# A change to a kernel

A Trainium2 kernel in raw Bass. Each change is traced through the code before it is run; then its result is given, and at the end why.

## The inputs

From the reference program:

~~~python
D_MODEL = 1024
BATCH = 1
SEQ = 256
DEPTH = 2
GRID_W = 64
CTX_LEN = 256
EPS = 1e-6
N_HEADS = 8
HEAD_DIM = 64
V_DIM = 2 * HEAD_DIM
QK_W = N_HEADS * 2 * HEAD_DIM
ATTN_W = N_HEADS * V_DIM
ROPE_HALF = HEAD_DIM // 2
ROPE_BASE = 10000.0
Q_BLOCK = 128
POOL_SIZES = (2, 4, 8, 16)
N_POOL_GROUPS = 4
POOL_W = D_MODEL
POOL_G = POOL_W // N_POOL_GROUPS
CONV_W = D_MODEL
CONV_K = 3
N_BRANCH = 3
N_MOD = 6
N_KEYS = 128
N_EXPERTS = N_KEYS * N_KEYS
PEER_HEADS = 8
PEER_TOPK = 16
PEER_QDIM = 256
PEER_HALF = PEER_QDIM // 2
PEER_CHUNK = 128
Q_OFF = 0
K_OFF = Q_OFF + QK_W
V_OFF = K_OFF + QK_W
POOL_OFF = V_OFF + ATTN_W
CIN_OFF = POOL_OFF + POOL_W
CB_OFF = CIN_OFF + CONV_W
CC_OFF = CB_OFF + CONV_W
GATE_OFF = CC_OFF + CONV_W
IN_W = GATE_OFF + N_BRANCH * D_MODEL
PLE_DIM = 256
MIX_WIDTH = D_MODEL
RET_HEAD_DIM = 128
RET_HEADS = (MIX_WIDTH // 2) // RET_HEAD_DIM
RET_WIDTH = RET_HEADS * RET_HEAD_DIM
MOBA_HEAD_DIM = 128
MOBA_WIDTH = MOBA_HEADS * MOBA_HEAD_DIM
def setup_inputs(seed=0):
    out = dict(first_inputs(seed))
    for name, value in second_inputs(seed + 1).items():
        if name != "x":
            out[name + "_2"] = value
    return out
def setup_inputs(seed=0):
    import zlib
    import numpy as np
    out = dict(_drawn_inputs(seed))
    spreads = {}
    factors = {'q_norm_g': 5.734,
     'k_norm_g': 5.631,
     'lam_vecs': 2.861,
     'attn_norm_g': 4.069,
     'pool_scale': 3.441,
     'norm_g_2': 2.954,
     'ret_norm_g_2': 6.261,
     'q_norm_g_2': 8.0,
     'k_norm_g_2': 8.0,
     'ple_norm_g_2': 15.82}
    for name, (base, spread) in spreads.items():
        noise = np.random.default_rng([zlib.crc32(name.encode()), seed]).standard_normal(out[name].shape)
        drawn = base * np.exp(spread * noise) if base else spread * noise
        out[name] = __import__('jax').numpy.asarray(drawn.astype(out[name].dtype))
    for name, factor in factors.items():
        out[name] = (out[name] * factor).astype(out[name].dtype)
    return out
~~~

## The kernel

This version passes the check below. Parts that the changes do not touch are left out, as marked.

~~~python
import itertools
import math
from contextlib import ExitStack
import numpy as np
import concourse.bass as bass
from concourse import mybir
F32 = mybir.dt.float32
U32 = mybir.dt.uint32
ALU = mybir.AluOpType
ACT = mybir.ActivationFunctionType
AX_X = mybir.AxisListType.X
P = 128
BANK = 512
D = 1024
KC = D // P
SEQ = 256
NT = 2
N_HEADS, HEAD_DIM = 8, 64
# ... lines 19 to 23 left out
PEER_HEADS, TOPK = 8, 16
STEPS = 2 * PEER_HEADS
RING, LAG = 16, 2
RING_BESIDE = 10
TAKEN, TAKEN_FROM = 4, 430
EARLY = (0, 1, 2)
# ... lines 30 to 35 stand in the diff
WIDER_FROM = 440
RET_HEADS = 4
AHEAD_GATES, AHEAD_BLOCKS = 4, 6
# ... lines 39 to 49 left out
class Signal:
    def __init__(self, sem, counts, step):
        self.sem, self.counts, self.step, self.n = sem, counts, step, 0
    def inc(self, ins, *key):
        self.n += self.step
        ins.then_inc(self.sem, self.step)
        if key:
            self.counts.put(key, self.n)
        return self.n
class Lane:
# ... lines 60 to 65 left out
    def inc(self, ins, *key):
        self.last = self.ops.inc(ins, *key)
    def until(self, signal, value):
        if self.passed.get(signal, 0) < value:
            self.e.wait_ge(signal.sem, value)
            self.passed[signal] = value
    def wait_ge(self, of, *key):
        signal = of.ops if isinstance(of, Lane) else of
        self.until(signal, signal.counts.at(key))
# ... lines 75 to 79 left out
    def mark(self, *key):
        self.ops.counts.put(key, max(self.ops.n, 1))
# ... lines 82 to 86 left out
        for first, last, program in sides:
# ... lines 88 to 91 left out
    for slot in main:
# ... lines 93 to 96 left out
class Kernel:
    def __init__(self, nc, ctx, counts, dram):
        self.nc, self.d, self.counts = nc, dram, counts
        def signal(name, step):
            return Signal(ctx.enter_context(nc.semaphore(name)), counts, step)
        self.pe = Lane("pe", nc.tensor, signal("pe_ops", 1))
        self.act = Lane("act", nc.scalar, signal("act_ops", 1))
        self.dve = Lane("dve", nc.vector, signal("dve_ops", 1))
        self.pool = Lane("pool", nc.gpsimd, signal("pool_ops", 1))
        self.sp = Lane("sp", nc.sync, signal("sp_ops", 1))
        self.engines = (self.pe, self.act, self.dve, self.pool)
        self.w_in = [signal(f"weights_landed{s}", 16) for s in range(4)]
        self.row_in = [signal(f"row_landed{s}", 16) for s in range(6)]
        self.start_in = signal("start_landed", 16)
        self.ctx_in = signal("ctx_landed", 16)
        self.c_in = signal("c_landed", 16)
        self.bmod_in = signal("b_mod_landed", 16)
        self.gain_in = signal("gain_landed", 16)
        self.lam_in = signal("lam_landed", 16)
        self.taps_in = signal("taps_landed", 16)
        self.band_in = signal("band_landed", 16)
# ... lines 118 to 123 stand in the diff
        self.mods_out = [signal(f"mods_stored{g}", 16) for g in range(3)]
        self.proj_out = signal("proj_stored", 16)
        self.conv_out_sem = signal("conv_stored", 16)
        self.gate_in = [signal(f"gate_rows_landed{c}", 16) for c in range(2)]
        self.gathered = [signal(f"gathered{s}", 16) for s in range(RING)]
        self.w_release, self.mod_slot = [None] * 4, {}
# ... lines 130 to 138 left out
        self.merged = sb("merged", 4, D)
# ... lines 140 to 143 left out
        self.tmp = sb("tmp", 4, BANK)
        self.ident = sb("ident", P)
        self.rope = sb("rope", 2, 4, 32)
        self.small = sb("small", 640)
        self.tmp2 = sb("tmp2", 4, BANK)
        self.mrow = sb("mrow", BANK)
        self.smallu = sb("smallu", 96, dt=U32)
        self.ps = ctx.enter_context(nc.psum_tensor("ps", [P, 8, BANK], F32))
        self.minus_half = self.small[:, 0:1]
# ... lines 153 to 158 stand in the diff
        return self.big[:, tile, 3 * D:4 * D]
    def end(self, lane, stage):
        lane.mark("end", stage, lane.name)
# ... lines 162 to 164 left out
    def load_w(self, sp, s, parts, release, *key):
        if self.w_release[s]:
            sp.wait_ge(self.pe, *self.w_release[s])
        for dst, src in parts[:-1]:
            self.w_in[s].inc(sp.e.dma_start(dst, src))
        self.w_in[s].inc(sp.e.dma_start(*parts[-1]), "w", *key)
        self.w_release[s] = release
    def wk(self, s, kc=KC):
        return self.w[s][:, 0:kc * BANK].rearrange("p (k n) -> p k n", k=kc)
    def load_row(self, sp, i, row, *key, dst=None):
        n = row.shape[-1]
        dst = self.bc[:, i, 0:n] if dst is None else dst
        self.row_in[i].inc(sp.e.dma_start(dst, row.broadcast_to((P, n))), "row", *key)
    def linear_load(self, sp, name, c, source, kc=KC, last=0):
        self.load_w(sp, c % 2, [(self.wk(c % 2, kc), source(c))], (name, "mm", c, last), name, c)
    def linear_sp(self, sp, name, chunks, source, kc=KC, last=0):
        for c in range(chunks):
            self.linear_load(sp, name, c, source, kc, last)
    def linear_pe(self, pe, name, lhs, tiles, chunks, out, kc=KC, rows=P, flip=0, guard=None, beside=None):
        nb = len(tiles)
        for c in range(chunks):
            s = c % 2
            pe.wait_ge(self.w_in[s], "w", name, c)
            for i, tile in enumerate(tiles):
                b = (c + flip) % 2 * nb + i
# ... lines 190 to 193 left out
                for k in range(kc):
                    ins = pe.e.matmul(self.ps[0:rows, b, :], lhs(k, tile), self.wk(s, kc)[:, k, :], start=k == 0, stop=k == kc - 1)
# ... lines 196 to 230 left out
    def norm_dve(self, dve, name, tiles, dst, slots, modulated):
# ... lines 232 to 244 left out
        for i, tile in enumerate(tiles):
# ... lines 246 to 252 left out
        dve.mark(name, "normed")
# ... lines 254 to 263 left out
        dve.inc(dve.x.scalar_tensor_tensor(out=gain, in0=scale, scalar=1.0, in1=gain, op0=ALU.add, op1=ALU.mult))
# ... lines 265 to 271 left out
    def expert_norm_dve(self, dve, name, tile):
# ... lines 273 to 277 left out
        dve.inc(dve.x.scalar_tensor_tensor(out=out, in0=self.h[:, tile, :], scalar=s, in1=gain, op0=ALU.mult, op1=ALU.mult))
        dve.inc(dve.x.tensor_tensor(out, out, shift, ALU.add), name, "normed", tile)
        if tile:
            dve.mark(name, "normed")
    def start_sp(self, sp):
        d = self.d
        self.mods_start_sp(sp)
        self.mod_load(sp, 0, 0)
        self.mod_load(sp, 1, 1)
# ... lines 287 to 289 left out
        self.mod_load(sp, 2, 2)
        self.mod_load(sp, 3, 3)
    def start_pool(self, pool):
        pool.inc(pool.e.iota(self.smallu[:, 64:80], pattern=[[1, TOPK]], base=0, channel_multiplier=0), "iota")
# ... lines 294 to 299 stand in the diff
    def mod_place(self, n):
        return slice((1 + n % 3) * P, (2 + n % 3) * P)
    def mods_start_sp(self, sp):
        self.c_in.inc(sp.e.dma_start(self.small[:, 32:48].rearrange("p (k s) -> p k s", s=2), self.d["c_cols"]), "c")
        self.bmod_in.inc(sp.e.dma_start(self.ident[:, :], self.d["ident"]))
        self.bmod_in.inc(sp.e.dma_start(self.small[:, 416:432], self.d["norm1_cols"]))
        self.bmod_in.inc(sp.e.dma_start(self.mrow[0:96, 0:P], self.d["b_mod"].rearrange("l (c n) -> (l c) n", n=P)), "b_mod")
# ... lines 307 to 312 stand in the diff
                sp.wait_ge(self.mods_out[(12 * l + c) % 3], "mods", 12 * l + c)
# ... lines 314 to 330 stand in the diff
        picked = self.ident[0:98, :].rearrange("p (g s) -> p g s", g=4)[:, :, 0:2]
        pe.wait_ge(self.act, "mod copied", n)
        ins = pe.e.matmul(self.ps[:, 6 + n % 2, P:P + 8], self.mrow[0:98, self.mod_place(n)], picked, start=True, stop=True)
        pe.inc(ins, "mod turned", n)
    def mod_out_act(self, act, n):
        l, c, at = n // 12, n % 12, self.mod_place(n)
        act.wait_ge(self.pe, "mod", n)
        if n >= 3:
            if (n - 3) % 12 < 4:
                act.wait_ge(self.pe, "mod turned", n - 3)
            else:
                act.wait_ge(self.mods_out[n % 3], "mods", n - 3)
        act.inc(act.e.copy(self.mrow[0:98, at], self.ps[0:98, 6 + n % 2, 0:P]), "mod copied", n)
        if 0 < c < 4:
            self.mod_column_act(act, n - 1)
        elif c >= 4:
            act.wait_ge(act, "mod copied", n)
            for g in range(4):
                stored = act.e.dma_start(self.d["mods"][l][:, c * BANK + g * P:c * BANK + (g + 1) * P], self.mrow[32 * g:32 * g + 2, at])
                self.mods_out[n % 3].inc(stored, *(("mods", n) if g == 3 else ()))
    def mod_column_act(self, act, n):
        first = 32 * (n // 12) + 8 * (n % 12)
        act.wait_ge(self.pe, "mod turned", n)
        act.inc(act.e.copy(self.mcol[:, first:first + 8], self.ps[:, 6 + n % 2, P:P + 8]), "mod column", n)
    def mod_columns_dve(self, dve, l):
        scale = self.mcol[:, 32 * l + 16:32 * l + 32].rearrange("p (k s) -> p k s", s=2)
        gain = self.small[:, 416 + 8 * l:424 + 8 * l].unsqueeze(2).broadcast_to((P, KC, 2))
        dve.wait_ge(self.bmod_in, "b_mod")
        dve.wait_ge(self.act, "mod column", 12 * l + 3)
        dve.inc(dve.x.scalar_tensor_tensor(out=scale, in0=scale, scalar=1.0, in1=gain, op0=ALU.add, op1=ALU.mult), "mod gain", l)
    def rstd_dve(self, dve, name, tiles, dst):
        n = len(tiles)
# ... lines 363 to 366 left out
        for i, tile in enumerate(tiles):
            dve.inc(dve.x.tensor_scalar(dst(i), self.h[:, tile, :], self.small[:, 8 + i:9 + i], None, ALU.mult), name, "scaled", i)
    def modulated_pe(self, pe, name, src, n):
        for k in range(KC):
            for t in range(n):
                if not k:
                    pe.wait_ge(self.dve, name, "scaled", t)
                ins = pe.e.transpose(self.ps[:, k, t * P:(t + 1) * P], src(t)[:, k * P:(k + 1) * P], self.ident[:, :])
            pe.inc(ins, name, "turn", k)
    def modulated(self, lane, name, l, streams, dst):
        for k in range(lane is self.dve, KC, 2):
            lane.wait_ge(self.pe, name, "turn", k)
            lane.wait_ge(self.dve, "mod gain", l)
# ... lines 380 to 414 left out
    def first_modulated(self, lane, stream, ks):
        for k in ks:
# ... lines 417 to 419 left out
            lane.wait_ge(self.dve, "mod gain", 0)
# ... lines 421 to 440 left out
    def mod_dve(self, dve):
        cT, sg = self.small[:, 32:48], self.small[:, 64:80]
# ... lines 443 to 449 left out
    def norm_rope_dve(self, dve, l, tile, scratch):
# ... lines 451 to 459 left out
        dve.inc(dve.x.tensor_tensor(qk, qk, ss.unsqueeze(2).broadcast_to((P, 32, 64)), ALU.mult))
        gg = g.rearrange("p (a d) -> p a d", a=2).unsqueeze(2).broadcast_to((P, 2, 16, 64))
        dve.inc(dve.x.tensor_tensor(qk4, qk4, gg, ALU.mult))
        self.rotate_dve(dve, qk, self.rope[:, 0, tile, :], self.rope[:, 1, tile, :], 32, 32, sq)
    def k_norm_dve(self, dve, l, tile, scratch):
# ... lines 465 to 471 left out
        dve.inc(dve.x.tensor_tensor(k, k, ss.unsqueeze(2).broadcast_to((P, 16, 64)), ALU.mult))
        dve.inc(dve.x.tensor_tensor(k, k, self.small[:, 192:256].unsqueeze(1).broadcast_to((P, 16, 64)), ALU.mult))
# ... lines 474 to 478 left out
    def norm_rope_pool(self, pool, l, tile):
# ... lines 480 to 482 left out
        pool.inc(pool.e.tensor_tensor(ss, ss, self.minus_half.broadcast_to((P, n)), ALU.pow), "rope", l, tile, "rstd")
    def rotate_dve(self, dve, x, cos, sin, segs, half, scratch):
        x1, x2 = x[:, :, 0:half], x[:, :, half:2 * half]
        c = cos.unsqueeze(1).broadcast_to((P, segs, half))
        s = sin.unsqueeze(1).broadcast_to((P, segs, half))
# ... lines 488 to 496 left out
    def columns(self, name, l, c):
        return self.d[name][l, c].rearrange("p (k n) -> p k n", n=BANK)
    def w_cols(self, l, first):
# ... lines 500 to 512 stand in the diff
        return 2 if tile < 2 else 4
    def conv_sp(self, sp, l, beside):
        self.taps_in.inc(sp.e.dma_start(self.small[:, 288:312].rearrange("p (k t) -> p k t", t=3), self.d["conv_w"][l]), "taps", l)
        for c in range(KC):
            s = c % 2
            view = self.w[s][:, 0:3 * D].rearrange("p (k g n) -> p k g n", k=KC, g=3)
# ... lines 519 to 524 stand in the diff
            view = self.w[s][:, 0:3 * D].rearrange("p (k g n) -> p k g n", k=KC, g=3)
            pe.wait_ge(self.w_in[s], "w", "conv", l, c)
            if c > 1:
                pe.wait_ge(self.dve, "conv", l, "out", c - 2)
            for g in (2, 0, 1):
                for k in range(KC):
                    ins = pe.e.matmul(self.ps[:, 3 * s + g, 0:n], view[:, k, g, :], self.xT[:, k, 0:n], start=k == 0, stop=k == KC - 1)
                pe.inc(ins, "conv", l, "mm", c, g)
            beside(c)
    def conv_act(self, act, l, n, beside):
        for c in range(KC):
            s = c % 2
            act.wait_ge(self.pe, "conv", l, "mm", c, 2)
            if c > 1:
                act.wait_ge(self.dve, "conv", l, "out", c - 2)
            act.inc(act.e.copy(self.tmp2[:, s, 0:n], self.ps[:, 3 * s + 2, 0:n]), "conv", l, "c gate", c)
            beside(c)
    def conv_dve(self, dve, l, streams):
# ... lines 543 to 548 left out
        for c in range(KC):
# ... lines 550 to 553 left out
            dve.wait_ge(self.act, "conv", l, "c gate", c)
            dve.wait_ge(self.pe, "conv", l, "mm", c, 1)
# ... lines 556 to 559 left out
            dve.inc(dve.x.tensor_tensor(self.bb[:, c * BANK:c * BANK + n], self.tmp2[:, 2 + s, 0:n], self.ps[:, 3 * s + 1, 0:n], ALU.mult),
                    "conv", l, "out", c)
            if c % 2:
                self.heads_norm_dve(dve, l, c // 2, self.tmp)
    def gated_sp(self, sp, l, branch, product, beside=None):
        name = ("gated", l, branch)
        n = 2
        for c in range(2):
            s = 0 if product == "conv" else c
            self.load_w(sp, s, [(self.wk(s), self.w_cols(l, GATE_OFF + branch * D + c * BANK))], (name, "gate", c, n - 1), name, "gate", c)
            if beside:
                beside(2 * c)
            if product == "conv":
                self.load_w(sp, 1, [(self.wk(1), self.columns("conv_out_w", l, c))], (name, "product", c, n - 1), name, "product", c)
            if beside:
                beside(2 * c + 1)
        if product == "pool":
            self.load_w(sp, 2, [(self.pool_w(), self.d["pool_w"][l].rearrange("p (g k n) -> p g k n", g=4, k=2))],
                        (name, "product", 1, n - 1), name, "product", 0)
# ... lines 579 to 582 left out
    def gated_pe(self, pe, l, branch, tiles, product, beside=None):
        name, n = ("gated", l, branch), len(tiles)
        for c in range(2):
            s = 0 if product == "conv" else c
            pe.wait_ge(self.w_in[s], "w", name, "gate", c)
# ... lines 588 to 596 left out
            for i, tile in enumerate(tiles):
# ... lines 598 to 601 left out
                if product == "conv":
                    pe.wait_ge(self.w_in[1], "w", name, "product", c)
# ... lines 604 to 607 left out
                else:
                    pe.wait_ge(self.w_in[2], "w", name, "product", 0)
# ... lines 610 to 618 left out
    def gated_act(self, act, l, branch, tiles, product, beside=None):
# ... lines 620 to 630 left out
    def gated_dve(self, dve, l, branch, tiles, product, first, scale_row=None, beside=None):
# ... lines 632 to 656 left out
    def pool_pe(self, pe, l, streams, project):
        tiles = list(range(2 * streams))
# ... lines 659 to 671 left out
    def pool_act(self, act, l, streams, project):
        tiles = list(range(2 * streams))
# ... lines 674 to 704 left out
    def att_pe(self, pe, l):
        units, key = self.att_units(), ("att", l)
        nu, total = len(units), len(units) * N_HEADS // 2
# ... lines 708 to 754 left out
    def att_act(self, act, l):
        units, key = self.att_units(), ("att", l)
        nu, total = len(units), len(units) * N_HEADS // 2
# ... lines 758 to 794 left out
    def att_dve(self, dve, l):
        units = self.att_units()
        nu = len(units)
        bank = lambda n: 2 * ((n + 2) % 4)
# ... lines 799 to 809 left out
        key, total = ("att", l), len(units) * N_HEADS // 2
# ... lines 811 to 846 left out
    def att_norm_pool(self, pool, l):
        ss = self.small[:, 256:264]
        for tile in range(2):
            pool.wait_ge(self.dve, "att norm", l, tile, "mean")
            pool.inc(pool.e.tensor_tensor(ss, ss, self.minus_half.broadcast_to((P, 8)), ALU.pow), "att norm", l, tile, "rstd")
    def residual_sp(self, sp, name, weight, l, last):
        self.linear_sp(sp, name, 2, lambda c: self.columns(weight, l, c), last=last)
    def tile_squares_act(self, act, name, tile):
        junk = self.tmp[:, 0:2, :].rearrange("p a b -> p (a b)")
# ... lines 856 to 874 left out
    def tile_turn_pe(self, pe, name, tile):
        for half in range(2):
            for j in range(4):
                k = 4 * half + j
                ins = pe.e.transpose(self.ps[:, 4 + 2 * tile + half, j * P:(j + 1) * P], self.norm_row(name, tile)[:, k * P:(k + 1) * P], self.ident[:, :])
# ... lines 880 to 885 left out
    def tile_product_pe(self, pe, name, c, tile):
        pe.wait_ge(self.w_in[c % 2], "w", name, c)
        for k in range(KC):
            ins = pe.e.matmul(self.ps[:, 2 * tile + c % 2, :], self.lhs(k, tile), self.wk(c % 2)[:, k, :], start=k == 0, stop=k == KC - 1)
# ... lines 890 to 892 left out
    def layer0_sp(self, sp):
        self.linear_load(sp, "q0", 0, lambda c: self.w_cols(0, c * BANK), last=1)
        self.ctx_in.inc(sp.e.dma_start(self.h[:, 2:4, :], self.d["ctx"].rearrange("b (t p) d -> p (b t) d", p=P)), "ctx rows")
# ... lines 896 to 911 stand in the diff
        self.pool_scale_sp(sp, 0)
        self.gated_sp(sp, 0, 1, "pool")
        self.after(sp, "pooled0")
        self.att_sp(sp, 0)
        self.mix_sp(sp, 0)
    def mix_sp(self, sp, l):
        self.gated_sp(sp, l, 0, None)
        self.first_q_in.inc(sp.e.dma_start(self.first_w(), self.columns("peer_wq", l, 0)[:, :, 0:2 * P]), "first wq", l)
        self.after(sp, ("att", l))
        self.mods_stored(sp, l, range(2, 6))
        self.load_row(sp, 0, self.mod_row(l, 0)(2), "gate2", l, 0)
# ... lines 923 to 928 stand in the diff
        return self.big[:, 1, 2 * D:4 * D].rearrange("p (k t) -> p k t", k=KC)
    def layer0_pe(self, pe):
        pe.wait_ge(self.bmod_in, "b_mod")
        pe.wait_ge(self.dve, "c silu")
        for n in range(3):
            self.mod_pe(pe, n)
        self.first_turn_pe(pe, 0, range(KC))
        self.mod_pe(pe, 3)
        self.mod_turn_pe(pe, 3)
        lhs = self.first_lhs(pe)
        def between_q(c, i):
            if (c, i) == (1, 0):
                self.first_turn_pe(pe, 1, range(4))
            elif (c, i) == (1, 1):
                self.first_turn_pe(pe, 1, range(4, KC))
# ... lines 944 to 961 stand in the diff
        self.after(pe, "convolved0")
        self.pool_pe(pe, 0, 1, True)
        self.end(pe, "pooled0")
# ... lines 965 to 968 left out
    def mix_turn_pe(self, pe, l, tile):
        pe.wait_ge(self.dve, ("gated", l, 0), "merge", 1, tile)
        for half in range(2):
            for j in range(4):
                k = 4 * half + j
                ins = pe.e.transpose(self.ps[:, 4 + 2 * tile + half, j * P:(j + 1) * P], self.merged[:, tile, k * P:(k + 1) * P], self.ident[:, :])
            pe.inc(ins, f"mT{l}", "turn", 2 * tile + half)
    def mix_product_pe(self, pe, l, tile, c):
        pe.wait_ge(self.w_in[c], "w", f"mix{l}", c)
        pe.wait_ge(self.act, ("gated", l, 0), "tanh", c, tile)
        pe.wait_ge(self.act, f"mT{l}", "turned", 2 * tile + 1)
        for k in range(KC):
            ins = pe.e.matmul(self.ps[:, 2 * tile + c, :], self.mixT()[:, k, tile * P:(tile + 1) * P], self.wk(c)[:, k, :],
                              start=k == 0, stop=k == KC - 1)
        pe.inc(ins, f"mix{l}", "mm", c, tile)
    def mix_pe(self, pe, l):
        name = ("gated", l, 0)
        self.after(pe, ("att", l))
        for tile in range(2):
            for c in range(2):
                pe.wait_ge(self.w_in[c], "w", name, "gate", c)
                for k in range(KC):
                    ins = pe.e.matmul(self.ps[:, 2 * tile + c, :], self.lhs(k, tile), self.wk(c)[:, k, :], start=k == 0, stop=k == KC - 1)
# ... lines 992 to 1000 left out
    def layer0_act(self, act):
        for n in range(2):
            self.mod_out_act(act, n)
        act.wait_ge(self.start_in, "start")
        self.first_norm_act(act, 0)
        for n in range(2, 4):
            self.mod_out_act(act, n)
        self.mod_column_act(act, 3)
# ... lines 1009 to 1011 left out
        def between_q(c, i):
            if c == 0 and i == 1:
                self.mod_out_act(act, 4)
                self.first_modulated(act, 1, range(4))
            elif c == 1 and i == 0:
                self.first_modulated(act, 1, range(4, KC))
            elif c == 1:
                self.mod_out_act(act, 5)
        for c in range(2):
            for i in range(2):
                act.wait_ge(self.pe, "q0", "mm", c, i)
                act.inc(act.e.copy(self.big[:, i, c * BANK:(c + 1) * BANK], self.ps[:, c * 2 + i, :]), "q0", "out", c, i)
# ... lines 1024 to 1032 stand in the diff
        self.after(act, "convolved0")
        self.pool_act(act, 0, 1, True)
        self.end(act, "pooled0")
# ... lines 1036 to 1044 left out
    def gate0_at(self, tile, c):
        return self.tmp[:, (0 if tile else 2) + c, :]
# ... lines 1047 to 1052 left out
    def mix_act(self, act, l):
# ... lines 1054 to 1057 left out
        self.mix_turned_act(act, l, 0)
        self.gate0_act(act, l, 1, 1)
        self.mix_turned_act(act, l, 1)
# ... lines 1061 to 1072 stand in the diff
        self.gated_dve(dve, 0, 2, [0, 1], "conv", True)
        self.end(dve, "convolved0")
        self.after(dve, "convolved0")
# ... lines 1076 to 1090 left out
    def mix_residual_dve(self, dve, l, tile, c):
        cols = slice(c * BANK, (c + 1) * BANK)
        hh, t = self.h[:, tile, cols], self.tmp[:, tile, :]
# ... lines 1094 to 1096 left out
    def mix_dve(self, dve, l):
        self.att_norm_dve(dve, l)
        dve.mark("att normed", l)
# ... lines 1100 to 1167 left out
    def band1_pe(self, pe):
# ... lines 1169 to 1172 left out
        pe.wait_ge(self.act, "mod copied", 20)
# ... lines 1174 to 1185 left out
    def layer1_pe(self, pe):
# ... lines 1187 to 1192 left out
        pe.wait_ge(self.w_in[0], "w", self.gated1(1), "product", 0)
# ... lines 1194 to 1276 left out
    def ahead_prep_sp(self, sp):
# ... lines 1278 to 1281 left out
        sp.wait_ge(self.dve, "ctx", "conv", "all")
# ... lines 1283 to 1297 left out
    def ahead_modulated(self, lane, turn):
        lane.wait_ge(self.dve, "mod gain", 1)
# ... lines 1300 to 1331 left out
    def ahead_gate_pe(self, pe):
        for g in range(AHEAD_BLOCKS):
            xT = self.aheadT() if g < AHEAD_GATES else self.ahead_convT()
            yield self.ahead_at(KC + g, 0)
            pe.wait_ge(self.w_in[g % 2], "w", "ahead gate", g)
# ... lines 1337 to 1368 left out
    def ahead_pe(self, pe):
        xT, place = self.aheadT(), self.ahead_place()
        proj_w, conv_w = self.ahead_w()
        for turn in range(KC):
            yield self.ahead_at(turn, 0)
            pe.wait_ge(self.w_in[0], "w", "ahead proj", turn)
# ... lines 1375 to 1384 left out
            pe.wait_ge(self.w_in[1], "w", "ahead conv", turn)
# ... lines 1386 to 1394 left out
    def ahead_act(self, act):
        place = self.ahead_place()
        for turn in range(KC):
# ... lines 1398 to 1409 left out
            act.wait_ge(self.pe, "ahead", "conv", turn, 2)
# ... lines 1411 to 1414 left out
    def ahead_dve(self, dve):
# ... lines 1416 to 1419 left out
        for turn in range(KC):
            yield self.ahead_at(turn, 36 / 40)
            dve.wait_ge(self.act, "ahead", "c gate", turn)
            dve.wait_ge(self.pe, "ahead", "conv", turn, 0)
# ... lines 1424 to 1429 left out
            dve.wait_ge(self.pe, "ahead", "conv", turn, 1)
            dve.inc(dve.x.tensor_tensor(self.ahead_convT()[:, turn, :], y, place[1], ALU.mult), "ahead", "convolved", turn)
    def side_plan(self, name, stages, first, last):
        total = sum(time for _, time, _ in stages)
        plan, at, n = {"emptied": []}, first, 0
        for stage, time, by in stages:
# ... lines 1436 to 1440 left out
    def slot(self, name, stage, share, lag=0):
# ... lines 1442 to 1454 left out
    def side_linear_sp(self, sp, name, stage, chunks, source, slots=(0, 1)):
# ... lines 1456 to 1458 left out
    def side_linear_pe(self, pe, name, stage, chunks, lhs, slots=(0, 1), first=0, n_all=None):
        n_all = n_all or 2 * chunks
        for c in range(chunks):
            s = slots[c % 2]
            for i in range(2):
                n = first + 2 * c + i
                for k in range(KC):
                    if k % 2 == 0:
                        yield self.slot(name, stage, (n + k / KC) / n_all)
                    if k == 0:
                        pe.wait_ge(self.w_in[s], "w", name, stage, c)
                        bank = self.side_take(pe, name, stage, n)
                    ins = pe.e.matmul(self.ps[:, bank, :], lhs(k, i), self.wk(s)[:, k, :], start=k == 0, stop=k == KC - 1)
                pe.inc(ins, name, stage, c, i)
    def side_copied_act(self, act, name, stage, chunks, dst, n_all=None):
# ... lines 1474 to 1489 left out
    def side_gated_pe(self, pe, name, stage, product, lhs, turned, ready=None):
        parts = 2 if product else 1
        for c in range(2):
            s = {None: c, "conv": 0, "pool": 1}[product]
            for i in range(2):
                n = 2 * parts * c + i
                for k in range(KC):
                    if k % 2 == 0:
                        yield self.slot(name, stage, (n + k / KC) / (4 * parts))
                    if k == 0:
                        pe.wait_ge(self.w_in[s], "w", name, stage, "gate", c)
                        bank = self.side_take(pe, name, stage, n)
                    ins = pe.e.matmul(self.ps[:, bank, :], lhs(k, i), self.wk(s)[:, k, :], start=k == 0, stop=k == KC - 1)
                pe.inc(ins, name, stage, "gate", c, i)
            for i in range(2 if product else 0):
# ... lines 1505 to 1508 left out
                if product == "conv":
                    for k in range(KC):
                        if k % 2 == 0:
                            yield self.slot(name, stage, (n + k / KC) / 8)
                        if k == 0:
                            pe.wait_ge(self.w_in[1], "w", name, stage, "product", c)
                            bank = self.side_take(pe, name, stage, n)
                        ins = pe.e.matmul(self.ps[:, bank, :], turned(k)[:, i * P:(i + 1) * P], self.wk(1)[:, k, :], start=k == 0, stop=k == KC - 1)
                else:
                    yield self.slot(name, stage, n / 8)
                    pe.wait_ge(self.w_in[0], "w", name, stage, "product", 0)
                    bank = self.side_take(pe, name, stage, n)
# ... lines 1521 to 1539 left out
    def side_gated_dve(self, dve, name, stage, product, sg, merged, src, first, scale_row=None):
# ... lines 1541 to 1565 left out
    def side_conv_pe(self, pe, name, stage, rhs):
        for c in range(KC):
            s = c % 2
            view = self.w[s][:, 0:3 * D].rearrange("p (k g n) -> p k g n", k=KC, g=3)
            for j, g in enumerate((2, 0, 1)):
                n = 3 * c + j
                for k in range(KC):
                    if k % 4 == 0:
                        yield self.slot(name, stage, (n + k / KC) / 24)
                    if k == 0:
                        pe.wait_ge(self.w_in[s], "w", name, stage, c)
                        bank = self.side_take(pe, name, stage, n)
# ... lines 1578 to 1605 left out
    def side_band_pe(self, pe, name, stage, src, band):
        for cc in range(KC):
            yield self.slot(name, stage, cc / KC)
            bank = self.side_take(pe, name, stage, cc)
# ... lines 1610 to 1617 left out
    def ctx_views(self):
        flat = self.big[:, :, :].rearrange("p a n -> p (a n)")
        early = flat[:, 12288:14336]
        tmp = self.tmp[:, :, :].rearrange("p a b -> p (a b)")
# ... lines 1622 to 1657 left out
    def ctx_pe(self, pe):
# ... lines 1659 to 1673 left out
        for n in range(4):
# ... lines 1675 to 1677 left out
            bank = self.side_take(pe, name, "turn", n)
# ... lines 1679 to 1685 left out
    def ctx_act(self, act):
# ... lines 1687 to 1701 left out
        for n in range(4):
# ... lines 1703 to 1706 left out
            bank = self.side_bank(name, "turn", n)
# ... lines 1708 to 1740 left out
        dve.inc(dve.x.scalar_tensor_tensor(out=gain, in0=scale, scalar=1.0, in1=gain, op0=ALU.add, op1=ALU.mult))
# ... lines 1742 to 1787 left out
    def ctx_att_pe(self, pe):
        name, v = "ctx", self.ctx_views()
        cols = lambda head: slice(head * P, (head + 1) * P)
        def turn_qk(head):
            if head == 0:
                pe.wait_ge(self.dve, name, "q normed")
            bank = self.side_take(pe, name, "att", 3 * head)
# ... lines 1795 to 1798 left out
        def scores(u):
            head, i = u // 2, u % 2
            bank = self.side_take(pe, name, "att", 3 * head + 1 + i)
# ... lines 1802 to 1809 left out
        def turn(u):
            bank = self.side_bank(name, "att", 3 * (u // 2) + 1 + u % 2)
# ... lines 1812 to 1815 left out
        def output(u):
            bank = self.side_bank(name, "att", 3 * (u // 2) + 1 + u % 2)
# ... lines 1818 to 1833 left out
    def ctx_att_act(self, act):
        name, v = "ctx", self.ctx_views()
        bank = lambda u: self.side_bank(name, "att", 3 * (u // 2) + 1 + u % 2)
# ... lines 1837 to 1867 left out
    def ctx_att_dve(self, dve):
        name, v = "ctx", self.ctx_views()
        lam = self.small[:, 80:84]
        for u in range(16):
            i = u % 2
            m, e, bank = v["m"][i], v["e"][i], self.side_bank(name, "att", 3 * (u // 2) + 1 + i)
# ... lines 1874 to 1965 left out
        first = 4
# ... lines 1967 to 1972 left out
    def peer_sp(self, sp, l, stream, row):
# ... lines 1974 to 1982 left out
        if stream:
            sp.wait_ge(self.dve, "peer00", "summed", 1)
# ... lines 1985 to 1994 left out
    def peer_pe(self, pe, l, stream):
# ... lines 1996 to 2005 left out
        def query(n):
            i, t0, t1 = items[n]
            c, g = i // 4, i % 4
            if stream or n > 1:
                pe.wait_ge(self.w_in[c % 2], "w", name, c)
# ... lines 2011 to 2020 left out
        def scores(step):
# ... lines 2022 to 2024 left out
            if step:
                pe.wait_ge(self.dve, name, "ranked", step - 1)
            if step >= 3 and step % 2:
                pe.wait_ge(self.dve, name, "eidxT", step // 2 - 1)
            elif step >= 4:
                pe.wait_ge(self.dve, name, "diag", step // 2 - 2)
# ... lines 2031 to 2078 left out
        for at, (kind, e) in enumerate(self.peer_order()):
            yield at
            part, n = e // PART, e % PART
            if kind == "u":
# ... lines 2083 to 2090 left out
                step, k = e // TOPK, e % TOPK
# ... lines 2092 to 2099 left out
            if n == 1:
                pe.wait_ge(self.dve, name, "diag", part)
                if part == 4:
                    pe.wait_ge(self.dve, name, "summed", 0)
                if stream and not part:
                    pe.wait_ge(self.dve, "peer00", "summed", 1)
# ... lines 2106 to 2130 left out
    def early_pe(self, pe, j, k):
        c = EARLY[j]
        s = self.in2_slot(0, c)
        if not k:
            pe.wait_ge(self.act, "x2T0", "turned", 1)
            pe.wait_ge(self.w_in[s], "w", "in20", c)
        ins = pe.e.matmul(self.ps[:, self.early_bank(j), :], self.early_x()[:, k, :], self.wk(s)[:, k, :], start=k == 0, stop=k == KC - 1)
# ... lines 2138 to 2147 left out
    def peer_act(self, act, l, stream):
# ... lines 2149 to 2181 left out
        for at, (kind, e) in enumerate(self.peer_order()):
            yield at
            if kind == "u":
# ... lines 2185 to 2188 left out
                if stream and e == 6:
                    act.wait_ge(self.dve, "peer00", "summed h", 1)
# ... lines 2191 to 2200 left out
                if l and e == 162:
                    act.wait_ge(self.dve, name, "summed h", 0)
# ... lines 2203 to 2208 left out
    def gate_exp_act(self, act, name, p, step):
        act.wait_ge(self.dve, name, "gate max", step)
# ... lines 2211 to 2219 left out
    def route_dve(self, dve, l, name, p, step):
        tile, cols = step // PEER_HEADS, slice(step % PEER_HEADS * TOPK, step % PEER_HEADS * TOPK + TOPK)
        dve.wait_ge(self.pe, name, "scores", step)
# ... lines 2223 to 2251 left out
        dve.wait_ge(self.act, name, "gate exp", step)
# ... lines 2253 to 2262 left out
        dve.inc(dve.x.scalar_tensor_tensor(out=g2, in0=g2, scalar=1.0, in1=x, op0=ALU.add, op1=ALU.mult), name, "weights", part)
# ... lines 2264 to 2276 left out
        for to, at in ((0, P // 2), (P // 2, 0)):
            rows = slice(at, at + P // 2)
            dve.inc(dve.x.tensor_tensor(t[to:to + P // 2, BANK:D], self.ps[rows, 3, :], self.bc[rows, 0, BANK:D], ALU.mult))
        dve.mark(name, "summed", tile)
# ... lines 2281 to 2284 left out
    def peer_dve(self, dve, l, stream):
# ... lines 2286 to 2301 left out
        for at, (kind, e) in enumerate(self.peer_order()):
# ... lines 2303 to 2307 left out
            tile, part, step, k = e // P, e // PART, e // TOPK, e % TOPK
# ... lines 2309 to 2359 left out
        elif e in (18, 19):
# ... lines 2361 to 2419 left out
        self.bias = self.big[:, 2, 2048:4096]
# ... lines 2421 to 2427 left out
    def second_setup_pe(self, pe):
        pe.wait_ge(self.tables_in, "flip")
# ... lines 2430 to 2433 left out
    def second_setup_act(self, act):
        b4 = self.bias.rearrange("p (h q k) -> p h q k", h=4, q=2)
        for qt in range(2):
            for a in range(2):
                act.wait_ge(self.pe, "bias mm", qt, a)
                act.inc(act.e.copy(b4[:, 2 * a:2 * a + 2, qt, :], self.ps[:, 4 + 2 * qt + a, :].rearrange("p (h k) -> p h k", h=2)), "bias", qt, a)
    def second_setup_pool(self, pool):
        b4 = self.bias.rearrange("p (h q k) -> p h q k", h=4, q=2)
        for qt in range(2):
            pool.wait_ge(self.act, "bias", qt, 1)
# ... lines 2444 to 2447 left out
        first = turn * 2048 + part * 1024 + s * BANK
# ... lines 2449 to 2486 left out
        first = [(0, 0), (1, 0), (0, 1), (1, 1), (2, 0), (2, 1)] if i else [(0, 1), (1, 1), (2, 1)]
        return first + [(c, t) for c in range(3, 8) for t in range(2)]
    def in2_pe(self, pe, i, c, t):
        s = self.in2_slot(i, c)
        pe.wait_ge(self.w_in[s], "w", f"in2{i}", c)
# ... lines 2492 to 2494 left out
    def second_first_pe(self, pe):
# ... lines 2496 to 2498 left out
        pe.wait_ge(self.act, "bias", 1, 1)
# ... lines 2500 to 2890 left out
        sp = self.sp
# ... lines 2892 to 3047 left out
~~~

## The check

Each version is built for the chip and then run in the instruction-level simulator with its race detector on. The run must end, and the outputs must be finite and agree with the reference within bounds. A version can fail by a data race, a semaphore race, a deadlock, NaN or inf, wrong values, a read of memory that it has not written, or a refusal by the build. The simulator fills memory that was never written with NaN and refuses most reads of bytes that still belong to an earlier tile.

## Change 1, to the kernel above

~~~diff
--- before.py
+++ after.py
@@ -30,6 +30,7 @@
 EARLY_FROM, EARLY_PACE = 224, 1.2
 IN2_SLOTS = (0, 1, 3, 0, 1, 3, 0, 1)
 QUERY_PACE, QUERY_PACE_1 = 1.6, 2.0
+SUMMED = range(6, 16)
 AHEAD_TURN, AHEAD_GATE = 24, 14
 PART, PARTS = 32, 8
 EARLY_Q, PREP_AT = (484, 486, 488, 491, 495), (21, 24)
@@ -118,6 +119,7 @@
         self.keys_in = signal("keys_landed", 16)
         self.first_q_in = signal("first_query_weights_landed", 16)
         self.ahead_in = signal("ahead_landed", 16)
+        self.bias_in = [signal(f"mod_bias_landed{i}", 16) for i in range(2)]
         self.tables_in = signal("tables_landed", 16)
         self.p_in = signal("p_landed", 16)
         self.stored = signal("stored", 16)
@@ -153,6 +155,7 @@
         self.root_2_pi = self.small[:, 1:2]
         self.iota = self.small[:, 48:64]
         self.mcol = self.small[:, 320:384]
+        self.ones = [self.small[:, 85 - i:87 - i] for i in range(2)]
     def side_lanes(self):
         return [e.beside() for e in (self.pe, self.act, self.dve, self.pool, self.sp)]
     def ba(self, tile):
@@ -294,6 +297,8 @@
     def start_dve(self, dve):
         dve.inc(dve.e.memset(self.minus_half, -0.5))
         dve.inc(dve.e.memset(self.root_2_pi, ROOT))
+        dve.inc(dve.e.memset(self.small[:, 84:87], 0.0))
+        dve.inc(dve.x.memset(self.small[:, 85:86], 1.0))
         dve.inc(dve.e.memset(self.ps[:, 6:8, 0:P], 0.0))
         dve.wait_ge(self.pool, "iota")
         dve.inc(dve.e.tensor_copy(self.iota, self.smallu[:, 64:80]))
@@ -307,6 +312,43 @@
     def mod_load(self, sp, n, slot):
         self.mod_slot[n] = slot
         self.load_w(sp, slot, [(self.wk(slot), self.columns("w_mod", n // 12, n % 12))], ("mod", n), "mod", n)
+    def summed_slot(self, n):
+        return 2 + (n + 1) % 2
+    def mod_bias(self, n):
+        return self.tmp[:, 2 + n % 2, :]
+    def mod_sum(self, n):
+        return self.merged[:, n % 4, :].rearrange("p (s n) -> p s n", s=2)
+    def summed_load(self, sp, n):
+        l, c = divmod(n, 12)
+        if n - 2 in SUMMED:
+            sp.wait_ge(self.dve, "mod summed", n - 2)
+            self.w_release[self.summed_slot(n)] = None
+        else:
+            sp.wait_ge(self.dve, "mod bias room")
+        self.bias_in[n % 2].inc(sp.e.dma_start(self.mod_bias(n)[0:1, :], self.d["b_mod"][l:l + 1, c * BANK:(c + 1) * BANK]), "bias", n)
+        self.mod_load(sp, n, self.summed_slot(n))
+    def summed_mods_dve(self, dve):
+        cT = self.small[:, 32:48]
+        for n in SUMMED:
+            slot, total = self.summed_slot(n), self.mod_sum(n)
+            w = self.wk(slot)
+            if n - 4 in SUMMED:
+                dve.wait_ge(self.pe, "mod", n - 4)
+            dve.wait_ge(self.w_in[slot], "w", "mod", n)
+            dve.wait_ge(self.bias_in[n % 2], "bias", n)
+            for k in range(KC):
+                for i in range(2):
+                    engine = dve.e if i else dve.x
+                    dve.inc(engine.scalar_tensor_tensor(out=total[:, i, :], in0=w[:, k, :], scalar=cT[:, 2 * k + i:2 * k + i + 1],
+                                                        in1=total[:, i, :] if k else self.mod_bias(n), op0=ALU.mult, op1=ALU.add))
+            dve.mark("mod summed", n)
+    def summed_pe(self, pe, n):
+        pe.wait_ge(self.dve, "mod summed", n)
+        for i in range(2):
+            for g in range(4):
+                ins = pe.e.matmul(self.ps[32 * g:32 * g + 2, 6 + n % 2, 0:P], self.ones[i], self.mod_sum(n)[:, i, g * P:(g + 1) * P],
+                                  start=i == 0, stop=i == 1)
+        pe.inc(ins, "mod", n)
     def mods_stored(self, sp, l, rows):
         for r in rows:
             for c in (2 * r, 2 * r + 1):
@@ -314,17 +356,20 @@
     def mod_pe(self, pe, n):
         cT, slot, bank = self.small[:, 32:48], self.mod_slot[n], 6 + n % 2
         w = self.wk(slot)
-        pe.wait_ge(self.w_in[slot], "w", "mod", n)
         if n >= 2:
             pe.wait_ge(self.act, "mod column" if (n - 2) % 12 < 4 else "mod copied", n - 2)
-        for k in range(KC):
+        if n in SUMMED:
+            self.summed_pe(pe, n)
+        else:
+            pe.wait_ge(self.w_in[slot], "w", "mod", n)
+            for k in range(KC):
+                for g in range(4):
+                    pe.e.matmul(self.ps[32 * g:32 * g + 2, bank, 0:P], cT[:, 2 * k:2 * k + 2], w[:, k, g * P:(g + 1) * P], start=k == 0, stop=False)
             for g in range(4):
-                pe.e.matmul(self.ps[32 * g:32 * g + 2, bank, 0:P], cT[:, 2 * k:2 * k + 2], w[:, k, g * P:(g + 1) * P], start=k == 0, stop=False)
-        for g in range(4):
-            m = 4 * n + g
-            ins = pe.e.matmul(self.ps[32 * g:32 * g + 2, bank, 0:P], self.ident[0:96, m:m + 1].broadcast_to((96, 2)), self.mrow[0:96, 0:P],
-                              start=False, stop=True)
-        pe.inc(ins, "mod", n)
+                m = 4 * n + g
+                ins = pe.e.matmul(self.ps[32 * g:32 * g + 2, bank, 0:P], self.ident[0:96, m:m + 1].broadcast_to((96, 2)), self.mrow[0:96, 0:P],
+                                  start=False, stop=True)
+            pe.inc(ins, "mod", n)
         if 0 < n % 12 < 4:
             self.mod_turn_pe(pe, n - 1)
     def mod_turn_pe(self, pe, n):
@@ -500,13 +545,15 @@
         return self.columns("w_in", l, first // BANK)
     def conv_cols(self, l, c):
         return self.d["w_conv"][l, c].rearrange("p (k g n) -> p k g n", g=3, n=P)
-    def project_act(self, act, name, tiles, first, chunks, flip=0, beside=None):
+    def project_act(self, act, name, tiles, first, chunks, flip=0, beside=None, between=None):
         nb = len(tiles)
         for c in range(chunks):
             for i, tile in enumerate(tiles):
                 at = (first(tile) + c) * BANK
                 act.wait_ge(self.pe, name, "mm", c, i)
                 act.inc(act.e.copy(self.big[:, tile, at:at + BANK], self.ps[:, (c + flip) % 2 * nb + i, :]), name, "out", c, i)
+                if between:
+                    between(c, i)
             if beside:
                 beside(c)
     def kv_chunk(self, tile):
@@ -519,6 +566,16 @@
             self.load_w(sp, s, [(view, self.conv_cols(l, c))],
                         ("conv", l, "mm", c, 1), "conv", l, c)
             beside(c)
+    def conv_mod_pe(self, pe, c):
+        if c < 2:
+            self.mod_pe(pe, 14 + c)
+        elif c == 2:
+            self.mod_turn_pe(pe, 15)
+    def conv_mod_act(self, act, c):
+        if c < 2:
+            self.mod_out_act(act, 14 + c)
+        elif c == 2:
+            self.mod_column_act(act, 15)
     def conv_pe(self, pe, l, n, beside):
         for c in range(KC):
             s = c % 2
@@ -896,16 +953,21 @@
         self.mod_load(sp, 4, 2)
         self.linear_load(sp, "q0", 1, lambda c: self.w_cols(0, c * BANK), last=1)
         kv = lambda c: self.linear_load(sp, "kv0", c, lambda c: self.w_cols(0, (2 + c) * BANK), last=3)
+        self.summed_load(sp, 6)
         kv(0)
         self.mod_load(sp, 5, 2)
         kv(1)
-        self.mod_load(sp, 6, 2)
+        for n in (7, 8, 9):
+            self.summed_load(sp, n)
         kv(2)
+        for n in (10, 11, 12):
+            self.summed_load(sp, n)
         kv(3)
-        self.mod_load(sp, 7, 2)
         self.norm_rope_sp(sp, 0)
-        self.conv_sp(sp, 0, lambda c: c and self.mod_load(sp, 7 + c, 2))
-        self.gated_sp(sp, 0, 2, "conv", lambda step: step or self.mod_load(sp, 15, 2))
+        for n in (13, 14):
+            self.summed_load(sp, n)
+        self.conv_sp(sp, 0, lambda c: c or self.summed_load(sp, 15))
+        self.gated_sp(sp, 0, 2, "conv")
         self.linear_sp(sp, "pool0", 2, lambda c: self.w_cols(0, POOL_OFF + c * BANK), last=1)
         self.after(sp, "convolved0")
         self.band_sp(sp, 0)
@@ -923,6 +985,14 @@
         self.expert_rows_sp(sp, l, f"norm2{l}0")
         self.keys_in.inc(sp.e.dma_start(self.peer_views()["keys"], self.d["keysT"][l]), f"peer{l}0", "keys")
         self.residual_sp(sp, f"mix{l}", "w_out", l, 1)
+    def kv_mod(self, c, i):
+        return 6 + c // 2 * 4 + i
+    def kv_mod_pe(self, pe, c, i):
+        pe.wait_ge(self.act, "kv0", "out", c - 1, 2 + i % 2)
+        self.mod_pe(pe, self.kv_mod(c, i))
+    def kv_mod_act(self, act, c, i):
+        if c % 2:
+            self.mod_out_act(act, self.kv_mod(c, i))
     def first_w(self):
         return self.big[:, 2, 0:2 * D].rearrange("p (k n) -> p k n", k=KC)
     def mixT(self):
@@ -944,18 +1014,18 @@
         self.linear_pe(pe, "q0", lhs, [0, 1], 2, self.act, guard=between_q, beside=lambda c: self.mod_pe(pe, 4 + c))
         pe.wait_ge(self.act, "q0", "out", 1, 1)
         pe.wait_ge(self.dve, "norm01", "modulated", KC - 1)
-        mod_in = {(0, 2): 4, (0, 3): 5, (2, 2): 6}
+        mod_in = {(0, 2): 4, (0, 3): 5, (2, 2): 8, (2, 3): 9}
         def bank_empty(c, i):
             if (c, i) in mod_in:
                 pe.wait_ge(self.act, "mod copied", mod_in[c, i])
+            if c % 2 and i:
+                self.kv_mod_pe(pe, c, i - 1)
         def between(c):
             if c % 2:
-                pe.wait_ge(self.act, "kv0", "out", c - 1, 3)
-                self.mod_pe(pe, 6 + c // 2)
+                self.kv_mod_pe(pe, c, 3)
         self.linear_pe(pe, "kv0", lhs, [0, 1, 2, 3], 4, self.act, flip=1, guard=bank_empty, beside=between)
         pe.wait_ge(self.act, "kv0", "out", 3, 3)
-        self.conv_pe(pe, 0, SEQ, lambda c: self.mod_pe(pe, 8 + c))
-        self.mod_turn_pe(pe, 15)
+        self.conv_pe(pe, 0, SEQ, lambda c: self.conv_mod_pe(pe, c))
         pe.wait_ge(self.dve, "conv", 0, "out", KC - 1)
         self.gated_pe(pe, 0, 2, [0, 1], "conv")
         self.end(pe, "convolved0")
@@ -1024,9 +1094,8 @@
                 between_q(c, i)
         act.wait_ge(self.dve, "norm01", "modulated", KC - 1)
         act.inc(act.x.copy(self.ctx_views()["early"], self.xT[:, :, SEQ:2 * SEQ]))
-        self.project_act(act, "kv0", [0, 1, 2, 3], self.kv_chunk, 4, flip=1, beside=lambda c: c % 2 and self.mod_out_act(act, 6 + c // 2))
-        self.conv_act(act, 0, SEQ, lambda c: self.mod_out_act(act, 8 + c))
-        self.mod_column_act(act, 15)
+        self.project_act(act, "kv0", [0, 1, 2, 3], self.kv_chunk, 4, flip=1, between=lambda c, i: self.kv_mod_act(act, c, i))
+        self.conv_act(act, 0, SEQ, lambda c: self.conv_mod_act(act, c))
         act.wait_ge(self.dve, "rope done", 0)
         self.gated_act(act, 0, 2, [0, 1], "conv")
         self.end(act, "convolved0")
@@ -1061,12 +1130,14 @@
         self.expert_norm_act(act, l, 0)
     def layer0_dve(self, dve):
         dve.wait_ge(self.start_in, "start")
+        dve.inc(dve.x.memset(self.tmp[:, 2:4, :], 0.0), "mod bias room")
         self.first_scaled_dve(dve, 0)
         self.mod_columns_dve(dve, 0)
         self.first_modulated(dve, 0, range(KC))
         dve.wait_ge(self.ctx_in, "ctx rows")
         self.first_scaled_dve(dve, 1)
         self.first_modulated(dve, 1, range(KC))
+        self.summed_mods_dve(dve)
         dve.wait_ge(self.act, "kv0", "out", 3, 3)
         self.conv_dve(dve, 0, 1)
         dve.mark("rope done", 0)
~~~

### Trace

1. Hunks in order.
- `SUMMED = range(6, 16)`: mods 6..15 take a new path.
- `bias_in[0..1]`: two DMA semaphores.
- `ones`: views of `small[:, 85:87]` and `small[:, 84:86]`, with two memsets in `start_dve`.
- New `summed_load`, `summed_mods_dve`, `summed_pe`: weight slots 2/3, `tmp[:, 2:4]`, all of `merged`, PSUM banks 6/7.
- `mod_pe`: its `w_in` wait moves into the branch for other n.
- `project_act` gains `between`; `conv_mod_pe/act` and `kv_mod*` re-place mods 6..15.
- `layer0_sp`, `layer0_pe`, `layer0_act`: new order, `mod_in` becomes {4, 5, 8, 9}.
- `layer0_dve`: memset of `tmp[:, 2:4]`, then `summed_mods_dve` before the conv.

2. Arithmetic. The memsets give small[84..86] = 0, 1, 0. So `ones[0]` = (1, 0) and `ones[1]` = (0, 1). The matmul computes lhsT.T @ rhs, so stream 0's column sums land in row 32g with zeros in row 32g+1, and `i=1` adds stream 1 to row 32g+1. DVE forms sum over k of w[p,k,:]*cT[p,2k+i], starting from `mod_bias(n)`, whose row 0 holds b_mod and whose other rows are zero. Summing over partitions adds the bias once. The old form picked chunk 4n+g of b_mod, and `b_mod[l:l+1, c*BANK:...]` with n = 12l+c is the same 512 values; n = 12 gives l=1, c=0. The values agree.

3. DVE hazards. Does `out=total, in1=total` read a stale sum? The i=0 instruction goes through `dve.x` and i=1 through `dve.e`. The body of `x` is left out. Its pairing here, zeros through `e` and then the overlapping 1.0 through `x`, fits waiting for the lane's earlier work. On that reading x at k waits for i=1 of k-1, which also covers the next i=1; i=0 and i=1 of one k write disjoint halves. All operands are fp32 SBUF with a `[P, 1]` pointer scalar, legal on VectorE.

4. Slots. `2 + (n + 1) % 2`: n=6→3, 7→2, 8→3, 15→2.
- n=6: slot 3 was released by ("mod", 3), and `load_w` waits for that on PE.
- n=7: slot 2 last held mod 5, release ("mod", 5), waited for.
- n=8: `sp.wait_ge(self.dve, "mod summed", 6)` replaces the cleared release. DVE is the only reader of those weights, so this suffices.
- n=14 and 15 leave releases ("mod", 14) and ("mod", 15), and those PE increments follow `pe.wait_ge(self.dve, "mod summed", n)`.
One load per slot semaphore is in flight, so increments of 16 cannot mix. `bias_in[n%2]` likewise: n=8 is issued only after DVE consumed n=6. The bias rows close by the same wait, and n=6, 7 by "mod bias room".

5. `merged`. `n % 4` gives 2, 3, 0, 1, 2,... Sum 10 overwrites sum 6's row after `dve.wait_ge(self.pe, "mod", 6)`; 15 waits for 11. PE reads after "mod summed". `gated_dve` writes `merged` later; its products come behind mod 15 in PE program order, and the Trainium skill (TensorE) states that matmuls complete in program order.

6. PSUM banks. kv0 with flip=1 uses banks 4..7 for even c and 0..3 for odd c. In c=1, `kv_mod_pe(1, 0)` is n=6, bank 6, waiting for out (0,2), which is bank 6; n=7 waits for (0,3), bank 7. n=8 waits for "mod copied" 6 and n=9 for 7. In c=2, tiles 2 and 3 refill banks 6 and 7 after `mod_in` waits for copies 8 and 9. In c=3, n=10..13 repeat that behind out (2,2) and (2,3). Conv uses `3*s+g`, banks 0..5, so 14 and 15 keep 6 and 7. Accumulation: the four `start` matmuls each sit in their own quadrant, and the PSUM page says first_mm clears per bank and quadrant, so they leave each other alone.

7. Turns for 12..15. `mod_pe(13)` ends with `mod_turn_pe(12)`, which waits for copy 12, made by ACT after out (3,2). ACT then copies out (3,3), waits for mod 13, copies it, and does column 12. `mod_pe(14)` waits for "mod column" 12; 15 waits for column 13, done inside `mod_out_act(14)`. `mod_turn_pe(15)` at conv c=2 follows copy 15 from c=1, and ACT's column 15 is at its own c=2. `mod_out_act(15)` needs "mod turned" 12, already done. Matched.

8. Can the queues lock?
- SP issues load 6, kv0, 5, kv1, 7, 8, 9, kv2, 10, 11, 12, kv3, 13, 14, conv0, 15, conv1.
- Loads 8 and 9 wait for sums 6 and 7, which need no PE mod of 6..15. So PE reaches mods 6..9 in c=1 without kv2.
- Load 12 waits for sum 10, which needs PE mod 6, issued at guard (1,1).
- PE mod 11 (guard (3,2)) and 12 (guard (3,3)) are already loaded before kv3.
- Mod 13 needs load 13, which waits for sum 11, which waits for PE mod 7. Done in c=1.
- Conv c=0 on SP waits for kv0 mm chunk 2; load 15 waits for sum 13. Conv c=1 is loaded next, and PE's mod 14 after conv c=0 has its load already.
- DVE starts `conv_dve` only after sum 15. PE's c=0 and c=1 do not need conv output ("if c > 1"), and ACT's do not either. No cycle. `norm_rope_sp` is left out; it stood before the conv loads already.

9. ACT within c=1: it copies out (1,0), then waits for mod 6, which PE issues at guard (1,1) waiting only on out (0,2) and DVE. So PE does not need a later ACT copy first. Closed. `mod_out_act(7)` waits for `mods_out[1]` "mods" 4, whose store is queued by copy 4. Closed.

10. `tmp[:, 2:4]` against other users. Could the first norm on ACT write these banks between memset and sum? The printed `tile_squares_act` uses `tmp[:, 0:2]`; the bodies of `first_norm_act` and `first_scaled_dve` are left out, so this remains unseen. `conv_act` uses `tmp2`; `heads_norm_dve` on `tmp` follows the sums on DVE; `gated_act` waits for "rope done". No printed line conflicts. Columns 84..86 of `small` lie beyond lam's 80:84 and sg's 64:80.

11. Weighing. No printed line yields a race, cycle or wrong number. The riskiest new access is the bias DMA into zeroed `tmp` rows and the reuse of slots 2 and 3 with releases cleared; `sp.wait_ge(self.dve, "mod summed", n - 2)` closes both, with "mod bias room" for the bias rows of n=6, 7. The remaining doubt is the unseen users of `tmp` and `merged` early on. The forecast is a pass.

Verdict before the run: it passes the check (chance of passing: 81 in 100).

### Result

The version passed the check. It also gave the right result on a Trainium2 chip.

## Why change 1 passed

A near version failed with a semaphore race:

~~~text
SemaphoreRace: SP (I-76) increments semaphore 126:mod_bias_landed from 16 to 32 and is not ordered after DVE (I-9483)'s wait for it >= 16, which can be met by SP (I-67) (incremented it to 16) and also by this update: on hardware the wait may pass after either.
~~~

From that version to this one:

~~~diff
--- before.py
+++ after.py
@@ -120,5 +120,5 @@
         self.first_q_in = signal("first_query_weights_landed", 16)
         self.ahead_in = signal("ahead_landed", 16)
-        self.bias_in = signal("mod_bias_landed", 16)
+        self.bias_in = [signal(f"mod_bias_landed{i}", 16) for i in range(2)]
         self.tables_in = signal("tables_landed", 16)
         self.p_in = signal("p_landed", 16)
@@ -323,7 +323,8 @@
         if n - 2 in SUMMED:
             sp.wait_ge(self.dve, "mod summed", n - 2)
+            self.w_release[self.summed_slot(n)] = None
         else:
             sp.wait_ge(self.dve, "mod bias room")
-        self.bias_in.inc(sp.e.dma_start(self.mod_bias(n)[0:1, :], self.d["b_mod"][l:l + 1, c * BANK:(c + 1) * BANK]), "bias", n)
+        self.bias_in[n % 2].inc(sp.e.dma_start(self.mod_bias(n)[0:1, :], self.d["b_mod"][l:l + 1, c * BANK:(c + 1) * BANK]), "bias", n)
         self.mod_load(sp, n, self.summed_slot(n))
     def summed_mods_dve(self, dve):
@@ -335,5 +336,5 @@
                 dve.wait_ge(self.pe, "mod", n - 4)
             dve.wait_ge(self.w_in[slot], "w", "mod", n)
-            dve.wait_ge(self.bias_in, "bias", n)
+            dve.wait_ge(self.bias_in[n % 2], "bias", n)
             for k in range(KC):
                 for i in range(2):
~~~

Two bias loads run ahead of any sum: `summed_load` for n=6 and n=7 both take the `else` branch and wait only for "mod bias room". SP can therefore issue the n=7 bias DMA while DVE still has to pass its wait for n=6, and no wait orders it after the n=6 bias DMA's increment either. With one shared `mod_bias_landed`, that wait is for 16 and the second DMA raises the count from 16 to 32. The message says just that: SP (I-76) "is not ordered after DVE (I-9483)'s wait for it >= 16". I-67 and I-76 are likely the bias loads for n=6 and n=7.

`self.bias_in[n % 2]` gives each load in flight its own semaphore. Reuse comes two sums later, behind `sp.wait_ge(self.dve, "mod summed", n - 2)`, which follows DVE's bias wait. The deciding rule is in the message; the Trainium skill's DMA page gives a remedy that meets it, a semaphore per in-flight slot.

The same step adds `self.w_release[self.summed_slot(n)] = None`. Without it load 12 would also wait for PE mod 10, which PE issues in kv0 chunk 3, while SP queues `kv(3)` after load 12. That would be a cycle by the printed code; the near version lacks this line too, but its message reports only the race.

The trace in hindsight. The forecast was right. Step 4 decided it: `bias_in[n%2]` with n=8 issued only after DVE consumed n=6, and the releases replaced by the sum wait. Step 8 found no cycle but did not say that the cleared release is what lets load 12 go ahead of `kv(3)`. Step 9 is false in "waiting only on out (0,2) and DVE": `mod_pe(6)` also waits for "mod copied" 4, made earlier on ACT. Step 3 guessed the body of `x`, and step 10 rested on left-out users of `tmp`; the pass shows no fault in either under the simulator, and the chip run gave the right result.

To carry over. When a change streams DMAs through alternating buffers, check how many loads can be issued before the first consumer's wait; it is enough for that wait that each of those has its own semaphore, is counted by that wait, or increments only after the increments that the wait counts; check too that a kept slot release does not wait for work queued behind the load.
